# A change to a kernel

A Trainium2 kernel in raw Bass. Each change is traced through the code before it is run; then its result is given, and at the end why.

## The inputs

From the reference program:

~~~python
D_MODEL = 1024
BATCH = 1
SEQ = 1024
DEPTH = 2
DEC_BATCH = 8
DEC_SEQ = 1
PAST_LEN = 8192
PAGE_SIZE = 128
N_EVEN = (DEPTH + 1) // 2
N_ODD = DEPTH // 2
S5_WIDTH = D_MODEL // 2
S5_GROUP = 16
S5_GROUPS = S5_WIDTH // S5_GROUP
S5_STATE = 64
MLA_HEADS = 16
MLA_NOPE = 64
MLA_ROPE = 32
MLA_V = 64
MLA_Q_LORA = 384
MLA_KV_LORA = 256
MLA_THETA = 10000.0
MLA_SCALE = 1.0 / math.sqrt(MLA_NOPE + MLA_ROPE)
SWA_HEADS = 16
SWA_KV_HEADS = 4
SWA_HD = 64
SWA_GQ = SWA_HEADS // SWA_KV_HEADS
WINDOW = 128
ROT_DIM = SWA_HD // 4
ROPE_THETA = 500000.0
SWA_SCALE = 1.0 / math.sqrt(SWA_HD)
D_FF = 2816
CONV_W = 3
EPS = 1e-6
NEG = -1e30
Q_BLOCK = 128
EVEN_IN = S5_WIDTH + MLA_Q_LORA + MLA_KV_LORA + MLA_ROPE
EVEN_MIX = S5_WIDTH + MLA_HEADS * MLA_V
ODD_IN = (SWA_HEADS + 2 * SWA_KV_HEADS) * SWA_HD
ODD_MIX = SWA_HEADS * SWA_HD
kernel_name = 'hybrid_s5_mla_swa_convffn_step'
~~~

The reference program's inputs, by name, type and shape:

~~~text
x_prompt: float32 [1, 1024, 1024]
x_sample: float32 [8, 1, 1024]
page_table: int32 [8, 64]
state_s5_re: float32 [1, 8, 32, 64]
state_s5_im: float32 [1, 8, 32, 64]
cache_mla_ckv: float32 [1, 640, 128, 256]
cache_mla_krope: float32 [1, 640, 128, 32]
cache_swa_k: float32 [1, 8, 128, 4, 64]
cache_swa_v: float32 [1, 8, 128, 4, 64]
state_ffn_conv: float32 [2, 8, 2, 2816]
norm_mix: float32 [2, 1024]
norm_ffn: float32 [2, 1024]
final_norm: float32 [1024]
e_w_in: float32 [1, 1024, 1184]
e_s5_lam_re: float32 [1, 32, 64]
e_s5_lam_im: float32 [1, 32, 64]
e_s5_log_dt: float32 [1, 32]
e_s5_b_re: float32 [1, 32, 64, 16]
e_s5_b_im: float32 [1, 32, 64, 16]
e_s5_c_re: float32 [1, 32, 16, 64]
e_s5_c_im: float32 [1, 32, 16, 64]
e_s5_d: float32 [1, 512]
e_s5_w_glu: float32 [1, 512, 512]
e_s5_b_glu: float32 [1, 512]
e_q_norm: float32 [1, 384]
e_w_uq: float32 [1, 384, 16, 96]
e_kv_norm: float32 [1, 256]
e_w_uk: float32 [1, 256, 16, 64]
e_w_uv: float32 [1, 256, 16, 64]
e_w_out: float32 [1, 1536, 1024]
o_w_in: float32 [1, 1024, 1536]
o_sinks: float32 [1, 16]
o_w_out: float32 [1, 1024, 1024]
f_w_gate: float32 [2, 1024, 2816]
f_w_up: float32 [2, 1024, 2816]
f_conv_w: float32 [2, 3, 2816]
f_conv_b: float32 [2, 2816]
f_w_down: float32 [2, 2816, 1024]
~~~

## The kernel

This version passes the check below. Parts that the changes do not touch are left out, as marked.

~~~python
import math
from contextlib import ExitStack
import numpy as np
import concourse.bass as bass
from concourse import mybir
F32 = mybir.dt.float32
F32R = mybir.dt.float32r
I32 = mybir.dt.int32
ALU = mybir.AluOpType
ACT = mybir.ActivationFunctionType
AX = mybir.AxisListType.X
P = 128
D = 1024
KD = D // P
T = 1024
NS = 8
# ... lines 17 to 23 left out
PAGES = PAST // PAGE
# ... lines 25 to 27 left out
QL, KVL = 384, 256
H = 16
NOPE, ROPE, DV = 64, 32, 64
# ... lines 31 to 35 left out
MLA_SCALE = 1.0 / float(np.sqrt(NOPE + ROPE))
SWA_SCALE = 1.0 / float(np.sqrt(HD))
MAGIC = 12582912.0
class Chain:
    def __init__(self, eng, sem, start):
        self.eng, self.sem, self.n, self.local = eng, sem, start, 0
# ... lines 42 to 45 left out
    def settle(self):
        self.eng.wait_ge(self.sem, self.n)
    def link(self, ins):
        self.mark(ins)
        self.settle()
# ... lines 51 to 56 left out
class Slabs:
    def __init__(self, nc, sb, sem, ones):
        self.nc, self.ones = nc, ones
# ... lines 60 to 75 left out
    def split(self, pool, s, n, kc):
# ... lines 77 to 83 left out
        nc.gpsimd.tensor_tensor(self.lo[:, s, 0:kc, :], raw, hi.bitcast(F32),
                                ALU.subtract).then_inc(self.split_done[s], 1)
    def products(self, pe, s, n, kc, x_hi, x_lo, before=()):
# ... lines 87 to 99 left out
def build(nc, A, O):
    with ExitStack() as outer:
        def scope(ctx):
            def sb(name, shape, dt=F32):
                return ctx.enter_context(nc.sbuf_tensor("sb_" + name, shape, dt))
# ... lines 105 to 107 left out
        def sem(name):
            return outer.enter_context(nc.semaphore(name))
        osb, _ = scope(outer)
        const_in = sem("const_in")
        ones = osb("ones", [P, P])
        slabs = Slabs(nc, osb, sem, ones)
        ident = osb("ident", [P, P])
# ... lines 115 to 127 left out
        V = nc.vector
# ... lines 129 to 131 left out
        with nc.Block() as block:
            @block.sync
            def _(sp):
                sp.dma_start(ident[:, :], A["ident"]).then_inc(const_in, 16)
# ... lines 136 to 140 left out
            def _(dve):
                nc.vector.memset(ones[:, :], 1.0)
                nc.vector.memset(eps[:, :], EPS)
                for s in range(2):
                    dve.sem_inc(slabs.split_done[s], 1)
                    dve.sem_inc(slabs.mm_done[s], 1)
                    dve.sem_inc(slabs.free[s], 1)
# ... lines 148 to 159 left out
        def norm_dve(dve, i, m, x, gain, acc, sq):
            if gain is not None:
                dve.wait_ge(norm_hi, 8 * i + m + 1)
                V.scalar_tensor_tensor(out=lo(m), in0=x, scalar=gain, in1=hi(m).bitcast(F32),
                                       op0=ALU.mult, op1=ALU.subtract).then_inc(norm_lo, 1)
# ... lines 165 to 169 left out
        def norm_sums(pe, i, acc, dst, t):
# ... lines 171 to 173 left out
            nc.tensor.matmul(dst(t), ones[:, :], acc[:, t * TT:(t + 1) * TT], start=True, stop=True).then_inc(norm_sum, 1)
        def norm_roots(act, i, dst, width):
            for t in range(3):
                act.wait_ge(norm_sum, 3 * i + t + 1)
                nc.scalar.activation(rstd[:, t * TT:(t + 1) * TT], dst(t), ACT.Sqrt,
                                     scale=1.0 / width, bias=eps[:, 0:1]).then_inc(norm_root, 1)
# ... lines 180 to 209 left out
        with ExitStack() as ctx:
# ... lines 211 to 228 left out
            with nc.Block() as block:
                @block.sync
                def _(sp):
# ... lines 232 to 236 left out
                    for q in range(2, 10):
                        slabs.load(sp, q % 2, q // 2 + n0, KD, A["e_w_in"][tile(q)])
                        if q == 7:
                            sp.wait_ge(tab_done, 1)
                            sp.dma_start(kr_rot[:, :, :], A["rot_mla"][0:ROPE]).then_inc(kr_in, 16)
# ... lines 242 to 254 left out
                def _(pe):
                    def lat_sums(i, a, *ts):
                        pe.wait_ge(lat_added, (2, 3)[i])
                        for t in ts:
                            if t == 2:
                                pe.wait_ge(lat_root, 3 * i + 1)
                            nc.tensor.matmul(tot(t), ones[:, :], a[:, thirds[t]], start=True, stop=True).then_inc(lat_sum, 1)
# ... lines 262 to 273 left out
                def _(act):
                    ch = Chain(act, act_chain, chain_at["act"])
                    act.wait_ge(par_in, 16)
                    nc.scalar.activation(dtv, par[:, 2, :], ACT.Exp).then_inc(dt_done, 1)
                    act.wait_ge(th_done, 1)
                    nc.scalar.activation(mag, v1, ACT.Exp).then_inc(dt_done, 1)
# ... lines 280 to 289 left out
                    nc.scalar.copy(v3(z[:, tile(0), :]), slabs.out[:, 0, :, 0:TT]).then_inc(slabs.free[0], 1)
# ... lines 291 to 305 left out
                def _(dve):
# ... lines 307 to 352 left out
                    def scale(i, r, c0, cols, g0):
# ... lines 354 to 374 left out
                    dve.sem_inc(tab_done, 1)
# ... lines 376 to 426 left out
        sel = zsb("dec_sel", [P, H])
# ... lines 428 to 442 left out
        with ExitStack() as ctx:
# ... lines 444 to 467 left out
            with nc.Block() as block:
# ... lines 469 to 479 left out
                def _(pe):
                    MM = nc.tensor.matmul
# ... lines 482 to 571 left out
                def _(act):
                    ch = Chain(act, act_chain, chain_at["act"])
                    act.wait_ge(bt_done, 1)
                    for r in range(2):
                        nc.scalar.copy(bpow[:, 0, r, :, :].rearrange("p a b -> p (a b)"), bank[:, 4 + r, :]).then_inc(bt_ev, 1)
                    for m in range(4):
                        nc.scalar.copy(u4[:, m, :, :], z[:, m, 0:T].rearrange("p (c j) -> p j c", j=LC)).then_inc(u_ready, 1)
                    for l in range(1, LC):
                        b0 = (0, 6, 4, 6)[l]
                        act.wait_ge(wst_done, l)
                        for r in range(2):
                            nc.scalar.copy(wst[:, l - 1, r, :, :].rearrange("p a b -> p (a b)"), bank[:, b0 + r, :]).then_inc(wst_ev, 1)
# ... lines 584 to 594 left out
                def _(dve):
# ... lines 596 to 619 left out
                    over = lambda ap, n: ap.unsqueeze(1).broadcast_to((P, n, NTILE5, 32))
                    by32 = lambda ap, n: ap.unsqueeze(3).broadcast_to((P, n, NTILE5, 32))
# ... lines 622 to 628 left out
                    V.tensor_tensor(bpow[:, 1:LC, 0, :, :], ws(0, 3), ws(1, 3), ALU.subtract)
                    tt(bpow[:, 1:LC, 1, :, :], ws(2, 3), ws(3, 3), ALU.add)
                    dve.sem_inc(bpow_done, 3)
                    zb = [v.unsqueeze(2).broadcast_to((P, NTILE5, 32)) for v in (zr, zi)]
# ... lines 633 to 637 left out
                    V.tensor_tensor(czw[:, 0], t3(0), t3(1), ALU.subtract)
                    tt(t3(2), t3(2), t3(3), ALU.add)
                    ts(czw[:, 1], t3(2), -1.0, None, ALU.mult)
                    dve.sem_inc(cz_done, 1)
# ... lines 642 to 648 left out
                    V.tensor_tensor(ca[:, :, 1, :, :], ws(2, 4), ws(3, 4), ALU.subtract).then_inc(ca_done, 1)
                    dve.wait_ge(ca_done, 1)
                    def products_of_steps():
                        for l in range(LC):
                            dve.wait_ge(kt_done, l + 1)
                            m = V.tensor_tensor(kt[:, l], bank[:, 4 + l, :].rearrange("p (m c) -> p m c", m=4),
                                                blk[:, :].unsqueeze(1).broadcast_to((P, 4, P)), ALU.mult)
# ... lines 656 to 660 left out
                    for q in range(4):
# ... lines 662 to 679 left out
                        dve.sem_inc(s_read, 1)
                        ch.mark(V.tensor_tensor(w[2], w[2], w[3], ALU.subtract))
                        fourth = ch.n
                        for part, ready in ((0, third), (1, fourth)):
                            upto(ready)
                            for k in range(4):
                                m = V.tensor_tensor_scan(g[:, part, k, :], mag4[:, 4 * q + k:4 * q + k + 1].broadcast_to((P, NC5)),
# ... lines 687 to 697 left out
                        V.tensor_tensor(hh[:, q % 2, 0, :, 4:NC5 + 4], w[0], w[2], ALU.subtract)
                        upto(ch.n)
                        ch.link(V.tensor_tensor(hh[:, q % 2, 1, :, 4:NC5 + 4], w[1], w[3], ALU.add))
                        dve.sem_inc(h_done, 1)
# ... lines 702 to 705 left out
                    b8 = lambda v: v.unsqueeze(2).broadcast_to((P, NTILE5, NS))
                    for r, (zs, zo, a0, a1, op) in enumerate(((zr, zi, ar, ai, ALU.subtract), (zi, zr, ai, ar, ALU.add))):
# ... lines 708 to 715 left out
                    dve.sem_inc(hs_done, 1)
                    for r, (a0, a1, op) in enumerate(((zr, zi, ALU.subtract), (zi, zr, ALU.add))):
# ... lines 718 to 720 left out
                    dve.sem_inc(fin_done, 1)
# ... lines 722 to 757 left out
        HG, QK = 4, NOPE + ROPE
        with ExitStack() as ctx:
# ... lines 760 to 772 left out
            pv_done, o_done = sem("mla_pv"), sem("mla_o")
# ... lines 774 to 790 left out
            with nc.Block() as block:
                @block.sync
                def _(sp):
# ... lines 794 to 799 left out
                    sp.dma_start(sel[:, :], A["sel"]).then_inc(dec_w_in, 16)
                @block.gpsimd
                def _(pool):
                    with pool.Fori(0, 4) as gi:
                        for pr in range(NPAIR):
                            big = pr % 2
                            pool.wait_ge(rinv_done, gi * NPAIR + (pr + 1))
                            nc.gpsimd.tensor_tensor(diag[:, big], ident[:, :].unsqueeze(1).broadcast_to((P, 2, P)),
                                                    rinv[:, 2 * big:2 * big + 2].unsqueeze(2).broadcast_to((P, 2, P)),
                                                    ALU.mult).then_inc(diag_done, 1)
                @block.tensor
                def _(pe):
                    MM = nc.tensor.matmul
                    with pe.Fori(0, 4) as gi:
                        def queries(tile, b0):
                            for t in range(3):
                                for k in range(3):
                                    m = MM(bank[:, b0 + t, 0:TT], wq[:, k, tile * P:(tile + 1) * P],
                                           z[:, 4 + k, t * TT:(t + 1) * TT], start=k == 0, stop=k == 2)
                            m.then_inc(proj, 1)
                        def keys(tile, b0):
                            for t in range(2):
                                for k in range(2):
                                    m = MM(bank[:, b0 + t, :], wkv[:, k, tile * P:(tile + 1) * P],
# ... lines 824 to 836 left out
                        for v, b0 in enumerate((5, 6, 7, 0)):
                            if v == 1:
                                pe.wait_ge(dve_ev, gi * 5 + 3)
                            for half in range(2):
                                tok = slice((2 * v + half) * P, (2 * v + half + 1) * P)
                                for k in range(2):
                                    m = MM(bank[:, b0, half * 256:half * 256 + 256], z[:, 7 + k, tok],
                                           wkv[:, k, 2 * P:4 * P], start=k == 0, stop=k == 1)
                            m.then_inc(proj, 1)
                        def scores(u):
# ... lines 847 to 851 left out
                            for c0 in range(0, (qb + 1) * P, 512):
                                c1 = min((qb + 1) * P, c0 + 512)
                                m = MM(score(u)[:, c0:c1], qg[:, h, qb * P:(qb + 1) * P], kg[:, h, c0:c1], start=True, stop=True)
                            m.then_inc(s_done, 1)
                        def turn(u):
                            qd, big, hh, qb, h = unit(u)
                            pe.wait_ge(exp_done, gi * UNITS + (u + 2))
                            for b, b0, nb in batches(u):
                                if b >= 2:
                                    pe.wait_ge(t_ev, gi * NB + b)
                                for q in range(nb):
                                    m = nc.tensor.transpose(bank[:, 5 + b % 2, q * P:(q + 1) * P],
                                                            prob[big][:, hh, (b0 + q) * P:(b0 + q + 1) * P], ident[:, :])
                                m.then_inc(t_done, 1)
                        def values(pr):
# ... lines 867 to 870 left out
                            for kb in range(qb + 1):
                                for hh in range(2):
                                    MM(bank[hh * DV:(hh + 1) * DV, 7, big * 256:big * 256 + P],
# ... lines 874 to 876 left out
                            for hh in range(2):
                                m = MM(bank[hh * DV:(hh + 1) * DV, 7, big * 256 + P:big * 256 + 2 * P], ones[:, 0:DV],
                                       diag[:, big, hh, :], start=True, stop=True)
                            m.then_inc(pv_done, 1)
# ... lines 881 to 893 left out
                def _(act):
                    act.sem_inc(exp_done, 1)
                    act.sem_inc(t_ev, 1)
                    with act.Fori(0, 4) as gi:
                        act.wait_ge(proj, gi * NPROJ + 1)
                        nc.scalar.copy(split3(qraw[:, :]), bank[:, 0:3, 0:TT]).then_inc(act_ev, 1)
                        act.wait_ge(proj, gi * NPROJ + 2)
                        for hh in range(2):
                            m = nc.scalar.copy(split3(qg[0:NOPE, hh, :]), bank[hh * NOPE:(hh + 1) * NOPE, 3:6, 0:TT])
                        m.then_inc(act_ev, 1)
                        act.wait_ge(proj, gi * NPROJ + 5)
                        for hh in range(2):
                            m = nc.scalar.copy(split2(kg[0:NOPE, 2 + hh, :]), bank[hh * NOPE:(hh + 1) * NOPE, 3:5, :])
                        m.then_inc(act_ev, 1)
                        for v, b0 in ((1, 6), (3, 0)):
                            act.wait_ge(proj, gi * NPROJ + (6 + v))
                            nc.scalar.copy(vg[:, 2 * v:2 * v + 2, :], split2(bank[:, b0, :])).then_inc(act_ev, 1)
                        def exponential(u):
# ... lines 912 to 915 left out
                            nc.scalar.activation(prob[big][:, hh, 0:(qb + 1) * P], score(u), ACT.Exp, scale=MLA_SCALE,
                                                 bias=nmx[:, u % 4:u % 4 + 1],
                                                 accum_out=rs[:, qd % 2, 2 * big + hh:2 * big + hh + 1]).then_inc(exp_done, 1)
                        def turned(u):
                            qd, big, hh, qb, _ = unit(u)
                            if qd >= 2:
                                act.wait_ge(pv_done, gi * NPAIR + (2 * (qd - 2) + big + 1))
                            for b, b0, nb in batches(u):
                                act.wait_ge(t_done, gi * NB + (b + 1))
                                nc.scalar.copy(probT[big][:, qd % 2, hh, b0:b0 + nb, :],
# ... lines 926 to 932 left out
                def _(dve):
                    ch = Chain(dve, dve_chain, chain_at["dve"])
                    dve.sem_inc(o_done, 1)
                    V.tensor_copy(kg[NOPE:QK, :, :], z[0:ROPE, 9, 0:T].unsqueeze(1).broadcast_to((ROPE, HG, T)))
# ... lines 937 to 940 left out
                    with dve.Fori(0, 4) as gi:
# ... lines 942 to 961 left out
                        def maximum(u):
# ... lines 963 to 967 left out
                            ch.link(V.tensor_reduce(mx[:, c], s, AX, ALU.max))
                            V.tensor_scalar(nmx[:, c], mx[:, c], -MLA_SCALE, None, ALU.mult).then_inc(mx_done, 1)
                        def inverse(pr):
                            big = pr % 2
                            dve.wait_ge(exp_done, gi * UNITS + (last_of(pr) + 2))
                            V.reciprocal(rinv[:, 2 * big:2 * big + 2],
                                         rs[:, pr // 2 % 2, 2 * big:2 * big + 2]).then_inc(rinv_done, 1)
                        def outputs(pr):
                            qd, big, _, qb, _ = unit(last_of(pr))
                            dve.wait_ge(pv_done, gi * NPAIR + (pr + 1))
# ... lines 978 to 995 left out
        UP, GP, HP = 16, 4, 32
        NU, CKS, CW = PAGES // UP, 3, KVL + ROPE
        NJ = CW // 32
        WU = NS * NU
        with ExitStack() as ctx:
            sb, ps = scope(ctx)
            page_row = sb("dec_page_row", [1, NS * PAGES], I32)
            ql, qr4 = sb("dec_ql", [P, 2, NS, H]), sb("dec_qr4", [P, NS, H])
            qall, qc = sb("dec_qall", [P, NS, KVL // 32, H]), sb("dec_qc", [P, 2, NJ, HP])
            cn = sb("dec_cn", [P, 2, NS, H])
            ck = sb("dec_ck", [P, CKS, UP, CW])
            ckT = sb("dec_ckT", [P, 2, UP, CW])
            flat = lambda c0, c1: z[:, c0:c1, :].rearrange("p a t -> p (a t)")
            prob = flat(0, 2)[:, 0:2 * UP * 32].rearrange("p (x t) -> p x t", x=2)
            probT = flat(2, 4)[:, 0:2 * UP * 32].rearrange("p (x t) -> p x t", x=2)
            o_all = flat(4, 6)[:, 0:NS * KVL].rearrange("p (n c) -> p n c", n=NS)
# ... lines 1012 to 1025 stand in the diff
                    page_row[0:1, w * UP + g * GP + pages[0]:w * UP + g * GP + pages[-1] + 1], engines=[kind], min_val=0,
                    max_val=POOL_PAGES - 1, skip_runtime_bounds_check_because="page numbers name pages of the pool")
                for q, page in zip(pages, numbers):
                    eng.dma_start(ck[:, w % CKS, g * GP + q, :], A["cache"][bass.ds(page, 1)].rearrange("a s c -> s (a c)")
                                  ).then_inc(page_in[(w % CKS) * 4 + g], 16)
            sp_pages, act_pages = (0, 1), (2, 3)
            def fetch_sp(sp, w):
                if w >= CKS:
                    sp.wait_ge(pv_done, w - CKS + 1)
                for g in range(4):
                    fetch(sp, mybir.EngineType.SP, w, g, sp_pages)
            def fetch_act(act, w):
                if w >= CKS:
                    act.wait_ge(pv_done, w - CKS + 1)
                for g in range(4):
                    fetch(act, mybir.EngineType.Activation, w, g, act_pages)
            with nc.Block() as block:
# ... lines 1043 to 1049 left out
                def _(pe):
                    MM = nc.tensor.matmul
                    pe.wait_ge(dec_w_in, 48)
                    for h in range(H):
                        for c in range(2):
                            m = MM(bank[:, 6, (c * H + h) * NS:(c * H + h + 1) * NS], wukT[:, h, c * P:(c + 1) * P],
                                   qs[0:NOPE, h, :], start=True, stop=True)
                    m.then_inc(pe_i, 1)
# ... lines 1058 to 1071 stand in the diff
                        pe.wait_ge(turned, 2 * w + half + 1)
                        if w >= 2 and half == 0:
                            pe.wait_ge(p_done, w - 1)
                        x, pages = w % 2, slice(half * UP // 2, (half + 1) * UP // 2)
                        for j in range(NJ):
                            for b in range(4):
                                m = MM(bank[quads[b], x, half * 256:half * 256 + 256], qc[quads[b], (w // NU) % 2, j, :],
                                       ckT[quads[b], x, pages, 32 * j:32 * j + 32], start=j == 0, stop=j == NJ - 1)
                        if half:
                            m.then_inc(s_done, 1)
# ... lines 1082 to 1087 stand in the diff
                            for g in range(4):
                                p = 4 * q + g
                                m = MM(bank[quads[g], 2 + x, 0:KVL], probT[:, x, 32 * p:32 * p + 32],
                                       ck[:, w % CKS, p, 0:KVL], start=q == 0, stop=q == GP - 1)
                        m.then_inc(pv_done, 1)
# ... lines 1093 to 1113 stand in the diff
                                   wuv[:, c, h * DV:(h + 1) * DV], olat[:, c, :, h], start=c == 0, stop=c == 1)
                    m.then_inc(pe_i, 1)
                by_block = lambda ap: ap.rearrange("p n (a j) h -> p a n j h", a=2)
                @block.scalar
                def _(act):
                    act.wait_ge(pages_in, 16)
                    for w in range(CKS):
                        fetch_act(act, w)
                    act.wait_ge(dve_i, 1)
                    for b in range(2, 4):
                        for j in range(4):
                            m = nc.scalar.copy(by_block(qall[quads[b]])[:, :, :, j, :], ql[quads[j]])
                    m.then_inc(q_copied, 1)
                    act.wait_ge(dve_i, 2)
                    for w in range(WU):
                        x, k = w % 2, slice(w % 2, w % 2 + 1)
                        act.wait_ge(mx_done, w + 1)
                        if w >= 2:
                            act.wait_ge(pt_done, w - 1)
                            act.wait_ge(o_ev, w - 1)
# ... lines 1134 to 1143 stand in the diff
                    for j in range(4):
                        V.tensor_copy(qr4[32 * j:32 * j + 32, :, :], qs[NOPE:QK, :, :].rearrange("p h n -> p n h"))
                    for c in range(2):
                        V.tensor_copy(cn[:, c], z[:, 7 + c, T:NT].unsqueeze(2).broadcast_to((P, NS, H)))
                    V.memset(qc[:, :, :, :], 0.0)
                    V.memset(m_all[:, :], NEG)
                    V.memset(l_all[:, :], 0.0)
                    V.memset(o_all[:, :, :], 0.0)
# ... lines 1152 to 1157 left out
                                m.then_inc(turned, 1)
                    turn(0, (0, 1))
                    dve.wait_ge(pe_i, 1)
                    ch.link(V.tensor_copy(ql[:, :, :, :], bank[:, 6, 0:2 * H * NS].rearrange("p (c h n) -> p c n h", c=2, h=H)))
                    dve.sem_inc(dve_i, 1)
                    for b in range(2):
                        for j in range(4):
# ... lines 1165 to 1178 stand in the diff
                    def maximum(w):
                        n, k = w // NU, slice(w % 2, w % 2 + 1)
                        old = m_all[:, n:n + 1]
                        dve.wait_ge(s_done, w + 1)
                        ch.link(V.tensor_reduce(cmax[:, 0:1], bank[:, w % 2, :], AX, ALU.max))
                        for b in range(1, 4):
                            V.tensor_copy(cmax[0:32, b:b + 1], cmax[quads[b], 0:1])
                        ch.link(V.tensor_copy(cmax[0:32, 4:5], m_all[0:32, n:n + 1]))
                        ch.link(V.tensor_reduce(mnew[0:32, :], cmax[0:32, :], AX, ALU.max))
                        for b in range(1, 4):
                            m = V.tensor_copy(mnew[quads[b], :], mnew[0:32, :])
                        ch.link(m)
                        V.tensor_tensor(drop[:, k], old, mnew[:, :], ALU.subtract)
                        V.tensor_scalar(nbias[:, k], mnew[:, :], -MLA_SCALE, None, ALU.mult).then_inc(mx_done, 1)
                        dve.wait_ge(mx_done, w + 1)
                        V.tensor_tensor(old, mnew[:, :], mnew[:, :], ALU.max)
                    def turn_prob(w):
                        dve.wait_ge(p_done, w + 1)
                        V.transpose(probT[:, w % 2, :], prob[:, w % 2, :]).then_inc(pt_done, 1)
                    def outputs(w):
                        n, k = w // NU, slice(w % 2, w % 2 + 1)
                        dve.wait_ge(pv_done, w + 1)
                        if w:
                            dve.wait_ge(o_ev, w)
                        V.scalar_tensor_tensor(out=l_all[:, n:n + 1], in0=l_all[:, n:n + 1], scalar=decay[:, k],
# ... lines 1204 to 1210 stand in the diff
                        if w + 1 < WU:
                            turn(w + 1, (0, 1))
                        if w:
                            outputs(w - 1)
                        maximum(w)
                        if w + 1 < WU:
                            turn(w + 1, (2,))
                        turn_prob(w)
# ... lines 1219 to 1248 stand in the diff
        ffn_small_in, ffn_c_done, ffn_act_done, ffn_a_done, ffn_ahi_done, ffn_alo_done = (
            sem("ffn_" + n) for n in ("small_in", "conv", "gelu", "a", "a_hi", "a_lo"))
        GROUPS = (6, 6, 5, 5)
        FFN_PAIRS = KF + 4 * len(GROUPS)
        a_hi, a_lo = at("ffn_a_hi", 16, [P, 6, NT], F32R), at("ffn_a_lo", 22, [P, 6, NT], F32R)
        g, c, u, a = (at("ffn_" + n, 28 + q, [P, NT + (2 if q == 0 else 0)], skip=32 if q else 0) for q, n in enumerate("gcua"))
# ... lines 1255 to 1302 left out
        def ffn_act(act, layer, n):
            k0 = layer * KF
            for gs in GROUPS:
                with act.Fori(0, gs) as ci:
# ... lines 1307 to 1312 left out
                    nc.scalar.copy(a_hi[:, bass.ds(ci, 1), :], a[:, :]).then_inc(ffn_ahi_done, 1)
                n, k0 = n + gs + KD // 2, k0 + gs
        def ffn_dve(dve, ch, layer, n, x, last):
            if layer == 0:
                dve.sem_inc(ffn_alo_done, 1)
# ... lines 1318 to 1321 left out
            for grp, gs in enumerate(GROUPS):
                base_n, k0 = ch.n, layer * KF + c0
                with dve.Fori(0, gs) as ci:
# ... lines 1325 to 1330 left out
                    dve.sem_inc(slabs.free[0], 1)
# ... lines 1332 to 1342 left out
                    dve.sem_inc(ffn_c_done, 1)
                    dve.wait_ge(slabs.mm_done[1], ci + (n + 2))
                    ch.link(V.tensor_tensor(v3(u[:, :]), v3(rstd), slabs.out[:, 1, :, 0:TT], ALU.mult))
                    dve.sem_inc(slabs.free[1], 1)
                    dve.wait_ge(ffn_act_done, ci + (k0 + 1))
                    ch.link(V.tensor_tensor(a[:, :], a[:, :], u[:, :], ALU.mult))
                    dve.sem_inc(ffn_a_done, 1)
                    dve.wait_ge(ffn_ahi_done, ci + (k0 + 1))
                    ch.link(V.tensor_tensor(a_lo[:, bass.ds(ci, 1), :], a[:, :],
                                            a_hi[:, bass.ds(ci, 1), :].bitcast(F32), ALU.subtract))
                    dve.sem_inc(ffn_alo_done, 1)
# ... lines 1354 to 1397 left out
        def out_parts(act, src, p, n):
# ... lines 1399 to 1401 left out
            for k in range(4):
                nc.scalar.copy((mA_hi, mB_hi)[p % 2][:, k, :], src(k)).then_inc(part_hi, 1)
        def out_rests(dve, src, p, p0):
            for k in range(4):
                dve.wait_ge(part_hi, p0 + 4 * p + k + 1)
                V.tensor_tensor((mA_lo, mB_lo)[p % 2][:, k, :], src(k), (mA_hi, mB_hi)[p % 2][:, k, :].bitcast(F32),
                                ALU.subtract).then_inc(part_lo, 1)
# ... lines 1409 to 1425 left out
        with ExitStack() as ctx:
# ... lines 1427 to 1433 left out
            with nc.Block() as block:
# ... lines 1435 to 1455 left out
                def _(pe):
# ... lines 1457 to 1461 left out
                    for q in range(12):
                        slabs.products(pe, q % 2, n_in + q // 2, KD, hi, lo, hooks[q] if q < 2 else ())
                        if q in (6, 8):
                            for v in ((0, 1), (2, 3))[q // 8]:
# ... lines 1466 to 1471 left out
                                for w in range(4):
                                    m = nc.tensor.transpose(extra[:, v % 2, w * P:(w + 1) * P],
                                                            z1[:, 10 + w % 2, (2 * v + w // 2) * P:(2 * v + w // 2 + 1) * P],
                                                            ident[:, :])
                                m.then_inc(vt_done, 1)
                @block.scalar
                def _(act):
# ... lines 1479 to 1488 left out
                    for v in range(4):
                        act.wait_ge(vt_done, v + 1)
                        nc.scalar.copy(vn[:, 2 * v:2 * v + 2, :].rearrange("p a b -> p (a b)"), extra[:, v % 2, :]).then_inc(vt_ev, 1)
                @block.vector
                def _(dve):
# ... lines 1494 to 1510 left out
                    for q in range(12):
# ... lines 1512 to 1515 left out
                        dve.sem_inc(slabs.free[q % 2], 1)
# ... lines 1517 to 1524 left out
        with ExitStack() as ctx:
            sb, ps = scope(ctx)
            sb("swa_fence", [P, 28 * NT])
            sinks = sb("sinks", [P, H])
# ... lines 1529 to 1548 left out
            pv_done, o_ev = sem("swa_pv_done"), sem("swa_o_ev")
            units = [(s, p, half) for s in range(2) for p in range(2) for half in range(2)]
# ... lines 1551 to 1556 left out
            with nc.Block() as block:
                @block.sync
                def _(sp):
# ... lines 1560 to 1571 left out
                    with sp.Fori(0, 3) as i:
                        for s in range(2):
                            sp.wait_ge(pv_done, i * UN + (4 * s + 6))
# ... lines 1575 to 1579 left out
                def _(pe):
                    MM = nc.tensor.matmul
                    pe.sem_inc(t_done, 4)
                    pe.sem_inc(pv_done, 2)
                    pe.wait_ge(mask_done, 1)
                    def scores(i, j):
                        s, p, half = units[j]
                        if p == 0 and half == 0:
                            pe.wait_ge(stage_in[s], i * 48 + 48)
                        pe.wait_ge(exp_done, i * UN + (j + 1))
                        mk = mask0_r[:, bass.ds(i, 1), :] if s == 0 else mask_r[:, :].unsqueeze(1)
                        b = [bank[:, 2 * (j % 2) + par, :] for par in range(2)]
                        for par in range(2):
                            MM(b[par].rearrange("p (a k) -> p a k", a=2), ident_r[:, :], mk.broadcast_to((P, 2, 2 * P)),
                               start=True, stop=False)
                        for a in range(2):
                            for par, rows in enumerate(par_rows):
                                m = MM(b[par][:, a * 2 * P:(a + 1) * 2 * P], q_s[rows, s, 4 * p + 2 * half + a, :],
                                       k_s[rows, s, p, :], start=False, stop=a == 1)
                        m.then_inc(s_done, 1)
                    def turn(i, j):
                        pe.wait_ge(prob_done, i * UN + (j + 1))
                        for kb in range(2):
                            pe.wait_ge([ta_ev, td_ev][kb], i * UN + (j + 1))
                            for a in range(4):
                                m = nc.tensor.transpose(bank[:, 4 + kb, a * P:(a + 1) * P],
                                                        prob[:, j % 2, a, kb * P:(kb + 1) * P], ident[:, :])
                            m.then_inc(t_done, 1)
                    def values(i, j):
                        s, p, half = units[j]
                        pe.wait_ge(ta_ev, i * UN + (j + 2))
                        pe.wait_ge(td_ev, i * UN + (j + 2))
                        pe.wait_ge(o_ev, i * UN + (j + 1))
                        for kb in range(2):
                            for par, rows in enumerate(par_rows):
                                d0 = p * P + par * HD
                                m = MM(bank[rows, 6 + j % 2, 0:2 * P], v_s[:, s, kb, d0:d0 + HD],
                                       probT[:, j % 2, kb, par * 2 * P:(par + 1) * 2 * P], start=kb == 0, stop=kb == 1)
                        m.then_inc(pv_done, 1)
# ... lines 1619 to 1635 left out
                def _(act):
                    act.sem_inc(exp_done, 2)
                    act.sem_inc(ta_ev, 1)
                    act.sem_inc(o_ev, 2)
                    def exponential(i, j):
                        act.wait_ge(mx_done, i * UN + (j + 1))
                        act.wait_ge(t_done, i * 2 * UN + (2 * j + 2))
                        for a in range(4):
                            nc.scalar.activation(prob[:, j % 2, a, :], bank[:, 2 * (j % 2) + a // 2, (a % 2) * 2 * P:(a % 2 + 1) * 2 * P],
                                                 ACT.Exp, scale=SWA_SCALE, bias=nm[:, j % 2, a:a + 1],
                                                 accum_out=rs[:, j % 2, a:a + 1])
                        nc.scalar.activation(es[:, j % 2, :], dsm[:, j % 2, :], ACT.Exp).then_inc(exp_done, 1)
                    def turned(i, j):
                        act.wait_ge(t_done, i * 2 * UN + (2 * j + 5))
                        act.wait_ge(pv_done, i * UN + (j + 1))
                        nc.scalar.copy(probT[:, j % 2, 0, :], bank[:, 4, :]).then_inc(ta_ev, 1)
                    def outputs(i, j):
                        s, p, half = units[j]
                        c0 = 4 * p + 2 * half
                        act.wait_ge(pv_done, i * UN + (j + 3))
                        nc.scalar.copy(mix1[:, c0:c0 + 2, bass.ds(i * 2 * P + s * P, P)],
                                       bank[:, 6 + j % 2, 0:2 * P].rearrange("p (a q) -> p a q", a=2)).then_inc(o_ev, 1)
# ... lines 1658 to 1672 left out
                def _(dve):
                    V = nc.vector
                    ch = Chain(dve, dve_chain, chain_at["dve"])
                    dve.sem_inc(td_ev, 1)
# ... lines 1677 to 1682 left out
                    def maximum(i, j):
                        s, p, half = units[j]
# ... lines 1685 to 1693 left out
                        V.tensor_tensor(heads(dsm), sink, heads(m4), ALU.subtract).then_inc(mx_done, 1)
# ... lines 1695 to 1702 left out
                    def turned(i, j):
                        dve.wait_ge(t_done, i * 2 * UN + (2 * j + 6))
                        dve.wait_ge(pv_done, i * UN + (j + 1))
# ... lines 1706 to 1729 left out
            NH = NS * H
            s_sb, snew, m_all, pn, es1, rin = (sb("dec1_" + n, [P, NH]) for n in ("s", "snew", "m", "pn", "es", "rin"))
# ... lines 1732 to 1736 left out
            with nc.Block() as block:
# ... lines 1738 to 1741 left out
                def _(pe):
                    MM = nc.tensor.matmul
# ... lines 1744 to 1757 left out
                    nc.tensor.transpose(bank[:, 2, 0:P], s_sb[:, :], ident[:, :]).then_inc(pe1, 1)
                    pe.wait_ge(dv1, 3)
                    MM(bank[:, 3, 0:P], ones[:, :], dg[:, :], start=True, stop=True).then_inc(pe1, 1)
                    pe.wait_ge(ac1, 1)
                    MM(bank[:, 4, 0:P], ones[:, :], s_sb[:, :], start=True, stop=True).then_inc(pe1, 1)
# ... lines 1763 to 1779 left out
                def _(dve):
# ... lines 1781 to 1796 left out
                    nh = lambda ap: ap.rearrange("p (n h) -> p n h", h=H)
# ... lines 1798 to 1800 left out
                    V.tensor_scalar(dg[:, :], ident[:, :], cm[:, 0:1], None, ALU.mult).then_inc(dv1, 1)
# ... lines 1802 to 1807 left out
                    V.tensor_tensor(nh(es1[:, :]), sink, nh(m_all[:, :]), ALU.subtract).then_inc(dv1, 1)
# ... lines 1809 to 1826 left out
        with ExitStack() as ctx:
# ... lines 1828 to 1834 left out
            with nc.Block() as block:
# ... lines 1836 to 1850 left out
                def _(pe):
# ... lines 1852 to 1856 left out
                    for t in range(3):
                        pe.wait_ge(norm_added, 7 * 4 + 7)
                        nc.tensor.matmul(end(t), ones[:, :], acc[:, thirds[t]], start=True, stop=True).then_inc(norm_sum, 1)
# ... lines 1860 to 1895 left out
def _rotary(width, rows, theta, positions, rotated=None):
    half = width // 2
# ... lines 1898 to 1903 left out
def _layout(I):
# ... lines 1905 to 1947 left out
    A["sel"] = np.tile(np.eye(2 * H, H, dtype=f), (4, 1))
# ... lines 1949 to 1992 left out
~~~

## The check

Each version is built for the chip and then run in the instruction-level simulator with its race detector on. The run must end, and the outputs must be finite and agree with the reference within bounds. A version can fail by a data race, a semaphore race, a deadlock, NaN or inf, wrong values, a read of memory that it has not written, or a refusal by the build. The simulator fills memory that was never written with NaN and refuses most reads of bytes that still belong to an earlier tile. The race detector takes semaphore waits and drains, with what follows from them, as order. Queue order serves between TensorE's matmuls and transposes, except in the row-tile case below; on another engine it does not order a compute instruction's write after an earlier compute instruction's read, whatever the distance. It also counts as data races, when nothing orders them, two engines on one PSUM bank and 32-partition quadrant, reads included; two matmuls from different row tiles of one tiling mode into one bank and quadrant; and two Pool instructions in which different Q7 cores both read or both write the same 16 partitions, the cores being counted from each operand's start partition. A wait on an engine's compute instruction covers its earlier compute instructions. Most reads of SBUF or PSUM bytes last written under another tensor's name are refused, padding included.

## Change 1, to the kernel above

~~~diff
--- before.py
+++ after.py
@@ -1012,14 +1012,13 @@
             m_all, l_all = sb("dec_m", [P, NS]), sb("dec_l", [P, NS])
             cmax, mnew = sb("dec_cmax", [P, 5]), sb("dec_mnew", [P, 1])
             nbias, drop, decay, rs = (sb("dec_" + n, [P, 2]) for n in ("nbias", "drop", "decay", "rs"))
-            top8, top, wts = sb("dec_top8", [NS, HP]), sb("dec_top", [NS, 4, HP]), sb("dec_w", [P, NS])
             lsel, rtot, olat = sb("dec_lsel", [P, NS, H]), sb("dec_rtot", [P, NS, H]), sb("dec_olat", [P, 2, NS, H])
             bank = ps("dec_bank", [P, 8, 512])
             page_in = [sem(f"dec_page_in{q}") for q in range(CKS * 4)]
-            pe_i, dve_i, act_i = sem("dec_pe_i"), sem("dec_dve_i"), sem("dec_act_i")
+            pe_i, dve_i = sem("dec_pe_i"), sem("dec_dve_i")
             q_ready, q_copied, turned, mx_done = sem("dec_q_ready"), sem("dec_q_copied"), sem("dec_turned"), sem("dec_mx")
             s_done, p_done, pt_done = sem("dec_s"), sem("dec_p"), sem("dec_pt")
-            pv_done, o_ev = sem("dec_pv"), sem("dec_o_ev")
+            pv_done, o_ev, own_done, own_ev = sem("dec_pv"), sem("dec_o_ev"), sem("dec_own"), sem("dec_own_ev")
             quads = [slice(32 * b, 32 * b + 32) for b in range(4)]
             def fetch(eng, kind, w, g, pages):
                 _, numbers = nc.values_load_multi_w_load_instructions(
@@ -1058,14 +1057,23 @@
                     pe.wait_ge(dve_i, 1)
                     for n in range(NS):
                         for half in range(2):
-                            MM(bank[0:H, n // 2, (n % 2) * KVL + half * P:(n % 2) * KVL + (half + 1) * P],
-                               cn[:, half, n, :], ident[:, :], start=True, stop=True)
-                            MM(bank[0:H, 7, n:n + 1], ql[:, half, n, :], z[:, 7 + half, T + n:T + n + 1],
+                            MM(bank[0:H, 3, n:n + 1], ql[:, half, n, :], z[:, 7 + half, T + n:T + n + 1],
                                start=half == 0, stop=False)
-                        m = MM(bank[0:H, 7, n:n + 1], qr4[0:ROPE, n, :], z[0:ROPE, 9, T + n:T + n + 1],
+                        m = MM(bank[0:H, 3, n:n + 1], qr4[0:ROPE, n, :], z[0:ROPE, 9, T + n:T + n + 1],
                                start=False, stop=True)
                     m.then_inc(pe_i, 1)
-                    pe.wait_ge(dve_i, 2)
+                    def own_values():
+                        for n in range(NS):
+                            for half in range(2):
+                                m = MM(bank[0:H, 4 + n // 2, (n % 2) * KVL + half * P:(n % 2) * KVL + (half + 1) * P],
+                                       cn[:, half, n, :], ident[:, :], start=True, stop=True)
+                        m.then_inc(own_done, 1)
+                    def blocks(n):
+                        pe.wait_ge(o_ev, NU * (n + 1))
+                        for half in range(2):
+                            m = MM(bank[:, 6, (half * NS + n) * H:(half * NS + n + 1) * H],
+                                   o_all[:, n, half * P:(half + 1) * P], sel[:, :], start=True, stop=True)
+                        return m
                     def scores(w, half):
                         if w % NU == 0 and half == 0:
                             pe.wait_ge(q_ready, w // NU + 1)
@@ -1082,6 +1090,8 @@
                     def values(w):
                         x = w % 2
                         pe.wait_ge(pt_done, w + 1)
+                        if w == 0:
+                            pe.wait_ge(own_ev, 1)
                         if w >= 2:
                             pe.wait_ge(o_ev, w - 1)
                         for q in range(GP):
@@ -1093,21 +1103,18 @@
                     scores(0, 0)
                     for w in range(WU):
                         scores(w, 1)
+                        if w == 0:
+                            own_values()
                         if w + 1 < WU:
                             scores(w + 1, 0)
                         values(w)
+                        if w % NU == 1 and w > NU:
+                            blocks(w // NU - 1)
+                    blocks(NS - 1)
                     pe.wait_ge(dve_i, 3)
-                    nc.tensor.transpose(bank[0:NS, 7, 0:P], m_all[:, :], ident[:, :]).then_inc(pe_i, 1)
+                    MM(bank[:, 7, 0:NS * H], ones[:, :], lsel.rearrange("p n h -> p (n h)"), start=True, stop=True
+                       ).then_inc(pe_i, 1)
                     pe.wait_ge(dve_i, 4)
-                    nc.tensor.transpose(bank[:, 5, 0:NS], top.rearrange("p a h -> p (a h)"), ident[0:NS, 0:NS]).then_inc(pe_i, 1)
-                    pe.wait_ge(dve_i, 5)
-                    MM(bank[:, 4, 0:NS * H], ones[:, :], lsel.rearrange("p n h -> p (n h)"), start=True, stop=True)
-                    for n in range(NS):
-                        for half in range(2):
-                            m = MM(bank[:, 0, (half * NS + n) * H:(half * NS + n + 1) * H],
-                                   o_all[:, n, half * P:(half + 1) * P], sel[:, :], start=True, stop=True)
-                    m.then_inc(pe_i, 1)
-                    pe.wait_ge(dve_i, 6)
                     for h in range(H):
                         for c in range(2):
                             m = MM(bank[(h % 2) * DV:(h % 2 + 1) * DV, 1, (h // 2) * NS:(h // 2 + 1) * NS],
@@ -1134,10 +1141,12 @@
                         nc.scalar.activation(prob[:, x, :], bank[:, x, :], ACT.Exp, scale=MLA_SCALE, bias=nbias[:, k],
                                              accum_out=rs[:, k])
                         nc.scalar.activation(decay[:, k], drop[:, k], ACT.Exp, scale=MLA_SCALE).then_inc(p_done, 1)
+                        if w == 0:
+                            act.wait_ge(own_done, 1)
+                            nc.scalar.copy(o_all[0:H, :, :].rearrange("p (a b) c -> p a (b c)", b=2), bank[0:H, 4:8, :]
+                                           ).then_inc(own_ev, 1)
                         if w >= 1 and w + CKS - 1 < WU:
                             fetch_act(act, w + CKS - 1)
-                    act.wait_ge(act_i, 1)
-                    nc.scalar.activation(wts[:, :], wts[:, :], ACT.Exp, scale=MLA_SCALE).then_inc(act_i, 1)
                 @block.vector
                 def _(dve):
                     ch = Chain(dve, dve_chain, chain_at["dve"])
@@ -1165,14 +1174,6 @@
                             m = V.tensor_copy(by_block(qall[quads[b]])[:, :, :, j, :], ql[quads[j]])
                     ch.mark(m)
                     turn(0, (2, 3))
-                    dve.wait_ge(pe_i, 2)
-                    ch.link(V.tensor_copy(m_all[0:H, :], bank[0:H, 7, 0:NS]))
-                    for b in range(1, 4):
-                        V.tensor_copy(m_all[quads[b], :], m_all[0:32, :])
-                    V.memset(l_all[0:H, :], 1.0)
-                    ch.link(V.tensor_copy(o_all[0:H, :, :].rearrange("p (a b) c -> p a (b c)", b=2), bank[0:H, 0:4, :]))
-                    dve.sem_inc(dve_i, 1)
-                    dve.wait_ge(q_copied, 1)
                     def queries(n):
                         V.tensor_copy(qc[:, n % 2, 0:NJ - 1, 0:H], qall[:, n, :, :])
                         V.tensor_copy(qc[:, n % 2, NJ - 1, 0:H], qr4[:, n, :]).then_inc(q_ready, 1)
@@ -1204,7 +1205,15 @@
                                                in1=rs[:, k], op0=ALU.mult, op1=ALU.add)
                         V.scalar_tensor_tensor(out=o_all[:, n, :], in0=o_all[:, n, :], scalar=decay[:, k],
                                                in1=bank[:, 2 + w % 2, 0:KVL], op0=ALU.mult, op1=ALU.add).then_inc(o_ev, 1)
+                    ch.settle()
+                    dve.wait_ge(q_copied, 1)
                     queries(0)
+                    dve.wait_ge(pe_i, 2)
+                    ch.link(V.tensor_copy(m_all[0:H, :], bank[0:H, 3, 0:NS]))
+                    for b in range(1, 4):
+                        V.tensor_copy(m_all[quads[b], :], m_all[0:32, :])
+                    ch.link(V.memset(l_all[0:H, :], 1.0))
+                    dve.sem_inc(dve_i, 1)
                     for w in range(WU):
                         if (w + 1) % NU == 0 and w + 1 < WU:
                             queries((w + 1) // NU)
@@ -1219,30 +1228,18 @@
                         if w + 1 < WU:
                             turn(w + 1, (3,))
                     outputs(WU - 1)
-                    ch.link(V.tensor_copy(cmax[:, 0:1], mnew[:, :]))
                     dve.wait_ge(o_ev, WU)
+                    ch.link(V.tensor_tensor(lsel[:, :, :], l_all[:, :].unsqueeze(2).broadcast_to((P, NS, H)),
+                                            sel[:, :].unsqueeze(1).broadcast_to((P, NS, H)), ALU.mult))
                     dve.sem_inc(dve_i, 1)
                     dve.wait_ge(pe_i, 3)
-                    ch.link(V.tensor_reduce(top8[:, :], bank[0:NS, 7, 0:P].rearrange("p (a h) -> p h a", a=4), AX, ALU.max))
-                    ch.link(V.tensor_copy(top[:, :, :], top8[:, :].unsqueeze(1).broadcast_to((NS, 4, HP))))
+                    nh = lambda ap: ap.rearrange("p (n h) -> p n h", h=H)
+                    ch.link(V.reciprocal(rtot[:, :, :], nh(bank[:, 7, 0:NS * H])))
+                    for c in range(2):
+                        m = V.tensor_tensor(olat[:, c], nh(bank[:, 6, c * NS * H:(c + 1) * NS * H]), rtot[:, :, :], ALU.mult)
+                    ch.link(m)
                     dve.sem_inc(dve_i, 1)
                     dve.wait_ge(pe_i, 4)
-                    V.tensor_tensor(wts[:, :], m_all[:, :], bank[:, 5, 0:NS], ALU.subtract).then_inc(act_i, 1)
-                    dve.wait_ge(act_i, 2)
-                    ch.link(V.tensor_tensor(l_all[:, :], l_all[:, :], wts[:, :], ALU.mult))
-                    V.tensor_tensor(lsel[:, :, :], l_all[:, :].unsqueeze(2).broadcast_to((P, NS, H)),
-                                    sel[:, :].unsqueeze(1).broadcast_to((P, NS, H)), ALU.mult)
-                    ch.link(V.tensor_tensor(o_all[:, :, :], o_all[:, :, :], wts[:, :].unsqueeze(2).broadcast_to((P, NS, KVL)),
-                                            ALU.mult))
-                    dve.sem_inc(dve_i, 1)
-                    dve.wait_ge(pe_i, 5)
-                    nh = lambda ap: ap.rearrange("p (n h) -> p n h", h=H)
-                    ch.link(V.reciprocal(rtot[:, :, :], nh(bank[:, 4, 0:NS * H])))
-                    for c in range(2):
-                        m = V.tensor_tensor(olat[:, c], nh(bank[:, 0, c * NS * H:(c + 1) * NS * H]), rtot[:, :, :], ALU.mult)
-                    ch.link(m)
-                    dve.sem_inc(dve_i, 1)
-                    dve.wait_ge(pe_i, 6)
                     V.tensor_copy(mixa[:, :, T:NT], bank[:, 1, 0:8 * NS].rearrange("p (a n) -> p a n", n=NS))
                     chain_at["dve"] = ch.n
         mid.close()
~~~

### Trace

1. Hunks in order.
- (a) Drops the tiles `top8`, `top`, `wts` and the semaphore `act_i`; adds `own_done` and `own_ev`.
- (b) Own-token scores move from bank 7 to bank 3. Own values become `own_values()` into banks 4 to 7. `blocks(n)` writes bank 6. The PE wait on `dve_i` 2 goes.
- (c) `values(0)` waits on `own_ev`.
- (d) The PE loop calls `own_values` and `blocks`. The final transposes go, and the `lsel` sum moves to bank 7.
- (e) ACT evacuates the own values into `o_all[0:H]`; the exponential of `wts` goes.
- (f) DVE loses its own-token section; `queries(0)` now comes before a new one.
- (g) The tail computes `lsel` directly from `l_all` and reads banks 7 and 6.

2. Is removing the weights mathematically sound? `maximum(w)` reduces the bank per partition, copies the quadrants into `cmax[0:32, 1..3]`, adds `m_all[0:32]`, and copies `mnew` back to every quadrant. `old` becomes the larger of itself and `mnew`, where `mnew` already includes it. All four blocks therefore hold the same maximum per head provided they start equal, and `V.tensor_copy(m_all[quads[b], :], m_all[0:32, :])` starts them equal. The old weight was exp(0) = 1, so dropping it leaves the values alone.

3. Rows 16 to 31 of each block: `qc` is zero there, so scores are 0, `mnew` is 0 and `l_all` and `o_all` are finite. `A["sel"]` is `np.eye(2 * H, H)` tiled, so those rows are zero in `sel` and contribute nothing. There is no 0 times inf.

4. Counters, with NU = 64/16 = 4 and WU = 32. `pe_i`: `ql` products 1, own scores 2, `lsel` sum 3, output product 4. DVE waits on 1, 2, 3, 4 in that order. `dve_i`: after `ql` 1, after the `l_all` memset 2, after `lsel` 3, after `olat` 4. ACT waits on 1 and 2; PE waits on 1, 3, 4. No printed line still uses `act_i` or `wts`. The counts agree.

5. What did the PE wait on `dve_i` 2 protect? Formerly DVE's reading of banks 0 to 3 and 7 before scores overwrote bank 0. Now bank 0 holds nothing from the own token. `scores(0, 0)` still takes `q_ready` 1 for `qc` and `turned` 1 for `ckT`. Bank 3 is read by `V.tensor_copy(m_all[0:H, :], bank[0:H, 3, 0:NS])`, and its next writer is `values(1)`, which waits on `pt_done` 2. DVE issues that increment long after the linked read, so the bank is free by then.

6. Does the own-score accumulation work in bank 3? For each n the group runs start at half 0, then half 1, then the 32-row `qr4` product, before n+1 starts. A start clears bits over bank 3, quadrant 0, but the earlier columns are finished and keep their data, as the Trainium skill's PSUM page says. The 128-row and 32-row products are not different row tiles of one tiling mode. The closed groups leave eight valid columns.

7. `queries(0)` earlier than before: it reads `qall`, whose DVE half ends at `ch.mark(m)`, closed by `ch.settle()`, and whose ACT half ends at `q_copied`, closed by `dve.wait_ge(q_copied, 1)`. `qr4` and the `qc` memset precede the linked `ql` copy. ACT increments `q_copied` after `dve_i` 1 only, so no cycle arises there.

8. `own_values()` in banks 4 to 7: bank 6 held the `ql` products, read by DVE in a linked copy before `dve_i` 1, for which PE waited. Each product is 16 rows by 128 columns, at column (n%2)*256 + half*128 of bank 4 + n//2: four separate pieces per bank. Every one has start and stop, so bit clearing harms nothing. `cn` was written before the `ql` link.

9. ACT copy at w = 0: the output is `o_all[0:H]` viewed as 16 x 4 x 512, the input `bank[0:H, 4:8, :]`, the same shape, and n = 2a + b lands at column b*256. The write follows DVE's zero memset through `dve_i` 1, then PE, then `own_done`. Could PE touch banks 4 to 7 meanwhile? After `own_values` it runs `scores(1, 0)` in bank 1, then `values(0)`, which waits on `own_ev`. No bank conflict appears.

10. Who orders ACT's write before DVE's use? `outputs(0)` waits on `pv_done` 1, which `values(0)` gives after `own_ev` 1. The copy covers all eight sequences at once, so later n are covered too. DVE makes no other access to `o_all` between the memset and `outputs(0)`.

11. Deadlock at the first trip: PE issues `scores(0, 0)`, `scores(0, 1)` (`s_done` 1), `own_values`, `scores(1, 0)`, which waits on `turned` 3. DVE runs `turn(1, (0, 1))`, then `maximum(0)`, then `turn(1, (2,))`, then `turn_prob(0)`, which waits on `p_done` 1. ACT gives `p_done` 1 after `mx_done` 1, before waiting on `own_done`, already on its way from PE. The body of `turn` is left out; its increments are not touched by the diff. Nothing waits in a circle.

12. `blocks`: called at w = 5, 9, ..., 29 with n = 0 to 6, then `blocks(7)`. At w = 5 it needs `o_ev` 4, which `values(5)` already required through w - 1 = 4. `o_ev` 4 means `outputs(3)`, the last of sequence 0, has finished. `blocks(7)` needs 32, and `outputs(31)` needs only `pv_done` 32, issued earlier. While DVE updates `o_all[:, n+1]`, PE reads `o_all[:, n]`: different bytes.

13. Bank 6 under `blocks`: ACT's read ended before `own_ev`, which PE passed at `values(0)`. Columns (half*8+n)*16 end at 256; DVE reads column block c*128 as n, h, matching. The read waits on `pe_i` 3, whose matmul follows every block on PE, and TensorE matmuls complete in order. `sel` is covered by PE's `dec_w_in` 48.

14. Tail: DVE waits on `o_ev` 32, which also covers the preceding `l_all` update, then links `lsel`. PE writes bank 7 after `dve_i` 3; ACT last read that bank before `own_ev`. Reciprocal and `olat` each have one PSUM input. Bank 1's last score readers precede `pt_done` 32, so the final product there is clear. `l_all[0:H]` starts at 1, set by a linked memset, so the own token is counted once.

15. Space shrinks in SBUF; one semaphore more is taken, and the total cannot be formed from the printed lines. The riskiest new access is ACT's write of `o_all[0:H]` against DVE's accumulation, closed by `pe.wait_ge(own_ev, 1)` before `values(0)` and `dve.wait_ge(pv_done, w + 1)`. No fault was found, so the forecast is that the version will pass.

Verdict before the run: it passes the check (chance of passing: 90 in 100).

### Result

The version passed the check. It also gave the right result on a Trainium2 chip.

## Why change 1 passed

A near version failed with a data race:

~~~text
RaceCondition: Single-core race (core 0)
READ(sb_dec_qall) without proper synchronization with prior op WRITE(sb_dec_qall) which is DVE instruction #952, but this READ is only synchronized with DVE instructions through #951.
Prior Instruction I-11418 : DVE TensorCopy out=[dt.float32@sb_dec_qall_set:[[1024, 32], [64, 2], [128, 8], [1, 16]]] in=[dt.float32@sb_dec_ql_set:[[256, 32], [1, 256]]] 
Current Instruction I-11431 : DVE TensorCopy wait:S[dec_q_copied]>=1 out=[dt.float32@sb_dec_qc_set:[[576, 128], [32, 8], [1, 16]]] in=[dt.float32@sb_dec_qall_set:[[1024, 128], [1, 128]]] 
~~~

From that version to this one:

~~~diff
--- before.py
+++ after.py
@@ -1206,4 +1206,5 @@
                         V.scalar_tensor_tensor(out=o_all[:, n, :], in0=o_all[:, n, :], scalar=decay[:, k],
                                                in1=bank[:, 2 + w % 2, 0:KVL], op0=ALU.mult, op1=ALU.add).then_inc(o_ev, 1)
+                    ch.settle()
                     dve.wait_ge(q_copied, 1)
                     queries(0)
~~~

`queries(0)` reads all 128 partitions of `qall`: DVE writes quadrants 0 and 1, ACT quadrants 2 and 3. `dve.wait_ge(q_copied, 1)` orders only ACT's half. DVE's copies end at `ch.mark(m)`, which counts but does not wait.

Before the change, `ch.link(V.tensor_copy(m_all[0:H, :], ...))` and one later link, on `o_all`, stood between that mark and `queries(0)`, and their settling covered the copies. The change moves the `m_all` link below `queries(0)`, so the added `ch.settle()` must do that work.

The near version differs by that line alone. Its message names DVE #952, a `TensorCopy` from `sb_dec_ql` to `sb_dec_qall`, and the reader waiting on `dec_q_copied` and writing `sb_dec_qc`. The reader was synchronised only through #951, so write #952 was uncovered.

The deciding rule: DVE program order does not make a same-engine read after write safe. The Vector engine page says so, and the message agrees. The new `o_all` path holds too: `own_ev` gates `values(0)`, whose `pv_done` gates `outputs(0)`. The version passed the check and was right on the chip; the near version on a chip is not run.

The trace in hindsight. Step 7 decided it: it pairs DVE's half with `ch.settle()` and ACT's half with `q_copied`. Two side statements are false, in steps 7 and 12, and one in step 2 is loose.
- Step 2, "`old` becomes the larger of itself and `mnew`": both inputs are `mnew`, so it becomes `mnew`; the value is the same, since `mnew` already includes `old`, and the conclusion stands.
- Step 7, "after `dve_i` 1 only": ACT also waits `pages_in` 16 first.
- Step 12, "needs only `pv_done` 32": `outputs(31)` also waits `o_ev` 31.

Step 11 rests on the left-out body of `turn`, and step 13 on left-out loads behind `dec_w_in` 48. Step 15 ranks `o_all` riskiest, while the near run broke at `qall`. The pass settles, for the check, the left-out `turn` counts and the space total.

To carry over. When a change moves a read ahead of a block of linked DVE instructions, check whether those links were what settled an earlier marked DVE write, and treat each producing engine's half of the buffer separately.
